# Placement of the sample-state additions (recurrent-state groups 1 to 3) relative to the end of the output-projection stage and the start of the feed-forward stage

A Trainium2 kernel in Tile, reviewed for correctness before it was run.

## The reference

~~~python
import jax, jax.numpy as jnp
from jax import lax
import numpy as np
D_MODEL = 2048
BATCH = 1
SEQ = 256
DEPTH = 1
DEC_BATCH = 1
DEC_SEQ = 32
PAST_LEN = 512
CHUNK = 64
D_POOL = 1024
POOL_WINDOWS = (2, 4, 8, 16)
N_POOL_GROUPS = 4
POOL_GROUP = D_POOL // N_POOL_GROUPS
POOL_HIST = max(POOL_WINDOWS) - 1
D_SSD = 2048
SSD_HEAD_DIM = 64
SSD_HEADS = D_SSD // SSD_HEAD_DIM
SSD_GROUPS = 2
HEADS_PER_GROUP = SSD_HEADS // SSD_GROUPS
D_STATE = 128
SSD_CONV = 4
CONV_DIM = D_SSD + 2 * SSD_GROUPS * D_STATE
D_MIX = D_POOL + D_SSD
D_IN_PROJ = D_POOL + D_SSD + CONV_DIM + SSD_HEADS
D_FF = 5632
FFN_CONV = 3
EPS = 1e-6
kernel_name = "pool_ssd_hybrid_streaming_step"
def rmsnorm(x, g):
    xf = x.astype(jnp.float32)
    y = xf * lax.rsqrt(jnp.mean(xf * xf, axis=-1, keepdims=True) + EPS)
    return (y * g.astype(jnp.float32)).astype(x.dtype)
def causal_dwconv(x, hist, w, b):
    k = w.shape[0]
    s = x.shape[1]
    ext = jnp.concatenate([hist.astype(x.dtype), x], axis=1)
    out = ext[:, 0:s] * w[0]
    for i in range(1, k):
        out = out + ext[:, i:i + s] * w[i]
    return out + b, ext[:, -(k - 1):]
def pool_mixer(u, hist, pos, w_pool, pool_scale):
    s = u.shape[1]
    ext = jnp.concatenate([hist.astype(u.dtype), u], axis=1)
    cs = jnp.cumsum(ext.astype(jnp.float32), axis=1)
    cs = jnp.pad(cs, ((0, 0), (1, 0), (0, 0)))
    end = cs[:, POOL_HIST + 1:]
    means = []
    for gi, w in enumerate(POOL_WINDOWS):
        sl = slice(gi * POOL_GROUP, (gi + 1) * POOL_GROUP)
        start = cs[:, POOL_HIST + 1 - w:POOL_HIST + 1 - w + s, sl]
        cnt = jnp.minimum(pos + 1, w).astype(jnp.float32)[None, :, None]
        means.append((end[..., sl] - start) / cnt)
    mean = jnp.concatenate(means, axis=-1)
    d = (mean - u.astype(jnp.float32)).astype(u.dtype)
    d = d.reshape(u.shape[0], s, N_POOL_GROUPS, POOL_GROUP)
    y = jnp.einsum('bsgc,gcd->bsgd', d, w_pool).reshape(u.shape)
    return y * pool_scale, ext[:, -POOL_HIST:]
def ssd_scan(xh, dt, A, Bm, Cm, D, h0):
    b, s = xh.shape[0], xh.shape[1]
    q = min(CHUNK, s)
    c = s // q
    G, J, P, N = SSD_GROUPS, HEADS_PER_GROUP, SSD_HEAD_DIM, D_STATE
    xc = (xh * dt[..., None]).reshape(b, c, q, G, J, P)
    Bc = Bm.reshape(b, c, q, G, N)
    Cc = Cm.reshape(b, c, q, G, N)
    a = jnp.moveaxis((dt * A).reshape(b, c, q, G, J), 2, -1)
    acum = jnp.cumsum(a, axis=-1)
    diff = acum[..., :, None] - acum[..., None, :]
    causal = jnp.tril(jnp.ones((q, q), dtype=bool))
    lmat = jnp.exp(jnp.where(causal, diff, -jnp.inf))
    cb = jnp.einsum('bclgn,bcsgn->bcgls', Cc, Bc)
    y_diag = jnp.einsum('bcgls,bcgjls,bcsgjp->bclgjp', cb, lmat, xc)
    decay_states = jnp.exp(acum[..., -1:] - acum)
    states = jnp.einsum('bclgn,bcgjl,bclgjp->bcgjpn', Bc, decay_states, xc)
    chunk_decay = jnp.exp(acum[..., -1])
    def step(h, inp):
        dec, st = inp
        return dec[..., None, None] * h + st, h
    h_last, h_prev = lax.scan(step, h0, (jnp.moveaxis(chunk_decay, 1, 0), jnp.moveaxis(states, 1, 0)))
    h_prev = jnp.moveaxis(h_prev, 0, 1)
    y_off = jnp.einsum('bclgn,bcgjpn,bcgjl->bclgjp', Cc, h_prev, jnp.exp(acum))
    y = (y_diag + y_off).reshape(b, s, G, J, P) + D[..., None] * xh
    return y, h_last
def ssd_mixer(z, xbc, dt_raw, conv_hist, h0, conv_w, conv_b, dt_bias, a_log, d_skip, norm_g):
    b, s = z.shape[0], z.shape[1]
    G, J, P, N = SSD_GROUPS, HEADS_PER_GROUP, SSD_HEAD_DIM, D_STATE
    xbc, new_conv = causal_dwconv(xbc, conv_hist, conv_w, conv_b)
    xbc = jax.nn.silu(xbc).astype(jnp.float32)
    xs = xbc[..., :D_SSD].reshape(b, s, G, J, P)
    Bm = xbc[..., D_SSD:D_SSD + G * N].reshape(b, s, G, N)
    Cm = xbc[..., D_SSD + G * N:].reshape(b, s, G, N)
    dt = jax.nn.softplus(dt_raw.astype(jnp.float32) + dt_bias.astype(jnp.float32)).reshape(b, s, G, J)
    A = -jnp.exp(a_log.astype(jnp.float32)).reshape(G, J)
    h0f = h0.astype(jnp.float32).reshape(b, G, J, P, N)
    y, h_last = ssd_scan(xs, dt, A, Bm, Cm, d_skip.astype(jnp.float32).reshape(G, J), h0f)
    y = y * jax.nn.silu(z.astype(jnp.float32)).reshape(b, s, G, J, P)
    yg = y.reshape(b, s, G, J * P)
    yg = yg * lax.rsqrt(jnp.mean(yg * yg, axis=-1, keepdims=True) + EPS)
    yg = yg * norm_g.astype(jnp.float32).reshape(G, J * P)
    y_out = yg.reshape(b, s, D_SSD).astype(z.dtype)
    return y_out, new_conv, h_last.reshape(b, SSD_HEADS, P, N).astype(h0.dtype)
def run_layer(x, pos, hist_pool, hist_sconv, h0, hist_fconv, p):
    xn = rmsnorm(x, p['norm_mix_pre'])
    proj = xn @ p['w_in']
    o1 = D_POOL
    o2 = o1 + D_SSD
    o3 = o2 + CONV_DIM
    u, z, xbc, dt_raw = proj[..., :o1], proj[..., o1:o2], proj[..., o2:o3], proj[..., o3:]
    y_pool, new_pool = pool_mixer(u, hist_pool, pos, p['w_pool'], p['pool_scale'])
    y_ssd, new_sconv, new_h = ssd_mixer(z, xbc, dt_raw, hist_sconv, h0, p['ssd_conv_w'], p['ssd_conv_b'],
                                        p['ssd_dt_bias'], p['ssd_a_log'], p['ssd_d'], p['ssd_norm'])
    mix = jnp.concatenate([y_pool, y_ssd], axis=-1) @ p['w_out']
    x = x + rmsnorm(mix, p['norm_mix_post'])
    hn = rmsnorm(x, p['norm_ffn_pre'])
    up = hn @ p['w_up']
    up, new_fconv = causal_dwconv(up, hist_fconv, p['ffn_conv_w'], p['ffn_conv_b'])
    gate, val = up[..., :D_FF], up[..., D_FF:]
    f = (jax.nn.silu(gate) * val) @ p['w_down']
    x = x + rmsnorm(f, p['norm_ffn_post'])
    return x, new_pool, new_sconv, new_h, new_fconv
def setup_inputs(seed: int = 0) -> dict:
    key = jax.random.key(seed)
    ks = jax.random.split(key, 32)
    f32 = jnp.float32
    nrm = lambda k, shape, sc: jax.random.normal(k, shape, f32) * sc
    gain = lambda k, shape: 1.0 + 0.1 * jax.random.normal(k, shape, f32)
    dt0 = jnp.exp(jax.random.uniform(ks[10], (DEPTH, SSD_HEADS), f32, np.log(1e-3), np.log(1e-1)))
    return {
        "x_prompt": nrm(ks[0], (BATCH, SEQ, D_MODEL), 1.0),
        "x_sample": nrm(ks[1], (DEC_BATCH, DEC_SEQ, D_MODEL), 1.0),
        "cache_pool": nrm(ks[2], (DEPTH, DEC_BATCH, POOL_HIST, D_POOL), 1.0),
        "state_ssd_conv": nrm(ks[3], (DEPTH, DEC_BATCH, SSD_CONV - 1, CONV_DIM), 1.0),
        "state_ssd": nrm(ks[4], (DEPTH, DEC_BATCH, SSD_HEADS, SSD_HEAD_DIM, D_STATE), 0.1),
        "state_ffn_conv": nrm(ks[5], (DEPTH, DEC_BATCH, FFN_CONV - 1, 2 * D_FF), 1.0),
        "norm_mix_pre": gain(ks[6], (DEPTH, D_MODEL)),
        "w_in": nrm(ks[7], (DEPTH, D_MODEL, D_IN_PROJ), D_MODEL ** -0.5),
        "w_pool": nrm(ks[8], (DEPTH, N_POOL_GROUPS, POOL_GROUP, POOL_GROUP), POOL_GROUP ** -0.5),
        "pool_scale": gain(ks[9], (DEPTH, D_POOL)),
        "ssd_conv_w": nrm(ks[11], (DEPTH, SSD_CONV, CONV_DIM), SSD_CONV ** -0.5),
        "ssd_conv_b": nrm(ks[12], (DEPTH, CONV_DIM), 0.02),
        "ssd_dt_bias": dt0 + jnp.log(-jnp.expm1(-dt0)),
        "ssd_a_log": jnp.log(jax.random.uniform(ks[13], (DEPTH, SSD_HEADS), f32, 1.0, 16.0)),
        "ssd_d": gain(ks[14], (DEPTH, SSD_HEADS)),
        "ssd_norm": gain(ks[15], (DEPTH, D_SSD)),
        "w_out": nrm(ks[16], (DEPTH, D_MIX, D_MODEL), D_MIX ** -0.5),
        "norm_mix_post": gain(ks[17], (DEPTH, D_MODEL)),
        "norm_ffn_pre": gain(ks[18], (DEPTH, D_MODEL)),
        "w_up": nrm(ks[19], (DEPTH, D_MODEL, 2 * D_FF), D_MODEL ** -0.5),
        "ffn_conv_w": nrm(ks[20], (DEPTH, FFN_CONV, 2 * D_FF), FFN_CONV ** -0.5),
        "ffn_conv_b": nrm(ks[21], (DEPTH, 2 * D_FF), 0.02),
        "w_down": nrm(ks[22], (DEPTH, D_FF, D_MODEL), D_FF ** -0.5),
        "norm_ffn_post": gain(ks[23], (DEPTH, D_MODEL)),
    }
def reference(x_prompt, x_sample, cache_pool, state_ssd_conv, state_ssd, state_ffn_conv,
              norm_mix_pre, w_in, w_pool, pool_scale, ssd_conv_w, ssd_conv_b, ssd_dt_bias,
              ssd_a_log, ssd_d, ssd_norm, w_out, norm_mix_post, norm_ffn_pre, w_up,
              ffn_conv_w, ffn_conv_b, w_down, norm_ffn_post):
    bp, sp = x_prompt.shape[0], x_prompt.shape[1]
    sd = x_sample.shape[1]
    dtp = x_prompt.dtype
    pos_p = jnp.arange(sp, dtype=jnp.int32)
    pos_s = PAST_LEN + jnp.arange(sd, dtype=jnp.int32)
    zp_pool = jnp.zeros((bp, POOL_HIST, D_POOL), dtp)
    zp_sconv = jnp.zeros((bp, SSD_CONV - 1, CONV_DIM), dtp)
    zp_h = jnp.zeros((bp, SSD_HEADS, SSD_HEAD_DIM, D_STATE), state_ssd.dtype)
    zp_fconv = jnp.zeros((bp, FFN_CONV - 1, 2 * D_FF), dtp)
    xp, xs = x_prompt, x_sample
    pool_p, pool_s, sconv_p, sconv_s, h_p, h_s, fconv_p, fconv_s = [], [], [], [], [], [], [], []
    for l in range(DEPTH):
        p = dict(norm_mix_pre=norm_mix_pre[l], w_in=w_in[l], w_pool=w_pool[l], pool_scale=pool_scale[l],
                 ssd_conv_w=ssd_conv_w[l], ssd_conv_b=ssd_conv_b[l], ssd_dt_bias=ssd_dt_bias[l],
                 ssd_a_log=ssd_a_log[l], ssd_d=ssd_d[l], ssd_norm=ssd_norm[l], w_out=w_out[l],
                 norm_mix_post=norm_mix_post[l], norm_ffn_pre=norm_ffn_pre[l], w_up=w_up[l],
                 ffn_conv_w=ffn_conv_w[l], ffn_conv_b=ffn_conv_b[l], w_down=w_down[l],
                 norm_ffn_post=norm_ffn_post[l])
        xp, a1, a2, a3, a4 = run_layer(xp, pos_p, zp_pool, zp_sconv, zp_h, zp_fconv, p)
        xs, b1, b2, b3, b4 = run_layer(xs, pos_s, cache_pool[l], state_ssd_conv[l], state_ssd[l],
                                       state_ffn_conv[l], p)
        pool_p.append(a1); sconv_p.append(a2); h_p.append(a3); fconv_p.append(a4)
        pool_s.append(b1); sconv_s.append(b2); h_s.append(b3); fconv_s.append(b4)
    return (xp, xs,
            jnp.stack(pool_p), jnp.stack(pool_s),
            jnp.stack(sconv_p), jnp.stack(sconv_s),
            jnp.stack(h_p), jnp.stack(h_s),
            jnp.stack(fconv_p), jnp.stack(fconv_s))
_drawn_inputs = setup_inputs
def setup_inputs(seed=0):
    import zlib
    import numpy as np
    out = dict(_drawn_inputs(seed))
    spreads = {}
    factors = {'ffn_conv_b': 3.462}
    for name, (base, spread) in spreads.items():
        noise = np.random.default_rng([zlib.crc32(name.encode()), seed]).standard_normal(out[name].shape)
        drawn = base * np.exp(spread * noise) if base else spread * noise
        out[name] = __import__('jax').numpy.asarray(drawn.astype(out[name].dtype))
    for name, factor in factors.items():
        out[name] = (out[name] * factor).astype(out[name].dtype)
    return out
~~~

## The kernel before

This version passed the check below.

Parts that the change does not touch are left out, as marked.

~~~python
from contextlib import ExitStack
import concourse.bass as bass
import concourse.tile as tile
from concourse import mybir
from concourse._compat import with_exitstack
from concourse.masks import make_identity
F32 = mybir.dt.float32
F32R = mybir.dt.float32r
AF = mybir.ActivationFunctionType
ALU = mybir.AluOpType
AX = mybir.AxisListType
PSUM = bass.MemoryType.PSUM
DRAM = bass.MemoryType.DRAM
P = 128
TC = {"schedule_with_timeline_sim": True}
D_MODEL = 2048
NP_ = 256
NS = 32
NT = NP_ + NS
D_POOL = 1024
D_SSD = 2048
CONV = 2560
HEADS = 32
D_FF = 5632
EPS = 1e-6
KD = D_MODEL // P
NX = D_SSD // P
NF = D_FF // P
NXC = CONV // P
NU = D_POOL // P
BLK = ((0, P), (P, P), (NP_, NS))
WINDOWS = (2, 4, 8, 16)
HALF = NF // 2
MW = 416
EVAC = 100
SUMS_AFTER = 2
XS_RATE = (0, 0, 1, 0, 1, 0, 1, 0)
Z_RATE = (1, 0, 1, 1, 0, 1, 1, 0)
TAIL = NT - P
NB = 768
CHUNKS = ((0, 1), (1, 1), (2, 1), (3, 1), (4, 1), (5, 1), (6, 2), (8, 2), (10, 2), (12, 2), (14, 2))
BUSY = 14
INPUT = (1, 2, 4, 8, 16)
COLS = (
# ... lines 45 to 48 left out
SUMS_AT = 11
TURN_AT = 13
# ... lines 51 to 73 left out
):
    nc = tc.nc
    act, dve, pool, pe, sp = nc.scalar, nc.vector, nc.gpsimd, nc.tensor, nc.sync
    const = ctx.enter_context(tc.tile_pool(name="const", bufs=1))
    wpool = ctx.enter_context(tc.tile_pool(name="wpool", bufs=4))
    apool = ctx.enter_context(tc.tile_pool(name="apool", bufs=16))
    bpool = ctx.enter_context(tc.tile_pool(name="bpool", bufs=20))
    acc_ps = ctx.enter_context(tc.tile_pool(name="acc_ps", bufs=5, space=PSUM))
    aux_ps = ctx.enter_context(tc.tile_pool(name="aux_ps", bufs=3, space=PSUM))
    dram = ctx.enter_context(tc.tile_pool(name="dram", bufs=1, space=DRAM))
    def aux(shape, name):
        return aux_ps.tile(shape, F32, tag="aux", name=name)
    def atile(name):
        return apool.tile([P, 2, NT], F32R, tag="a", name=name)
    def btile(name):
        return bpool.tile([P, NT], F32, tag="b", name=name)
# ... lines 90 to 102 left out
    def fetch_w(view, kb, nk, c0, nc_):
        raw = wpool.tile([P, nk, nc_], F32, tag="raw", name="raw")
# ... lines 105 to 108 left out
    def split_w(raw, kb, nk, nc_, after=()):
        out = []
        step = min(nk, 1024 // nc_)
        for k in range(0, nk, step):
            n = min(step, nk - k)
            hi = wpool.tile([P, n, nc_], F32R, tag="hi", name="whi")
            lo = wpool.tile([P, n, nc_], F32R, tag="lo", name="wlo")
# ... lines 116 to 127 left out
    def project(view, groups, acts, ksplit, before=None, done=None, spare=(), hold=(), behind=None, wait=()):
        n_all = sum(-(-w // P) for _, w in groups)
        accs = [acc_ps.tile([P, NT], F32, tag="acc", name="acc") for m in range(n_all - len(spare))]
# ... lines 131 to 154 left out
    def blocks_out(d, t, src, pool_, bufs=1):
        s = pool_.tile([P, NT], F32, tag="blocks", bufs=bufs, name="blocks")
# ... lines 157 to 162 left out
    up_ = upool.enter_context(tc.tile_pool(name="upool", bufs=1))
    start = ExitStack()
    xin = start.enter_context(tc.tile_pool(name="xin", bufs=1))
    busy = xin.tile([P, NT], F32R, name="busy")
    pin(dve.memset(busy.bitcast(F32), 1.0))
    win = w_in
    O_Z, O_X = D_POOL, D_POOL + D_SSD
    raws = []
    xg = xin.tile([P, KD * (1 + NT)], F32, name="xg")
# ... lines 172 to 176 left out
    PIECES = (slice(2 * P, 4 * P), slice(4 * P, NB), slice(0, 2 * P))
    def first_load(i):
        kb, n = CHUNKS[i]
        raw = wpool.tile([P, n, NB], F32, tag="raw" if n > 1 else ("hi", "lo")[i % 2], name="raw")
# ... lines 181 to 189 left out
    w_dt = xin.tile([P, KD, HEADS], F32, name="w_dt")
    pin(sp.dma_start(out=w_dt, in_=w_dt_in))
    first_load(9)
    cols = const.tile([P, sum(n for _, n in COLS)], F32, name="cols")
    pin(sp.dma_start(out=cols, in_=cols_in))
    hp = const.tile([HEADS, 3], F32, name="hp")
# ... lines 196 to 200 left out
    ones = const.tile([P, P], F32, name="ones")
    pool.memset(ones, 1.0)
    eps_t = const.tile([P, 1], F32, name="eps_t")
    pool.memset(eps_t, EPS)
    warm = const.tile([P, 1], F32, name="warm")
    pin(act.activation(warm, eps_t, AF.Copy))
    ident = const.tile([P, P], F32, name="ident")
    make_identity(nc, ident)
    tri = const.tile([P, P], F32, name="tri")
# ... lines 210 to 212 left out
    rec = const.tile([P, 16], F32, name="rec")
    for t in range(16):
        pool.memset(rec[:, t : t + 1], 1.0 / (t + 1))
    scan_one = const.tile([HEADS, NT], F32, name="scan_one")
# ... lines 217 to 220 left out
    NE = 4
    ebuf = [const.tile([P, 326], F32, name=f"ebuf{i}") for i in range(NE)]
    ubuf = [up_.tile([P, 350], F32, name=f"ubuf{i}") for i in range(4)]
    xn = []
    first = [aux([P, NT], "acc_x") for _ in range(2)]
    first += [acc_ps.tile([P, NT], F32, tag="acc", name="acc") for _ in range(5)]
# ... lines 227 to 230 left out
    sq2 = xin.tile([P, 2 * NT], F32, name="sq2")
    def prepare(i):
        kb, n = CHUNKS[i]
        raw = raws.pop(0)
        w = xin.tile([P, n, 2 * NB], F32R, tag="w", bufs=3, name="w")
        hi, lo = w[:, :, :NB], w[:, :, NB:]
# ... lines 237 to 266 left out
    def squares(q):
# ... lines 268 to 270 left out
        o = xin.tile([P, 2 * NT], F32, tag="sq", bufs=1, name="sq")
        pin(act.activation(o, src, AF.Square))
        pin(dve.tensor_tensor(sq2, sq2, o, op=ALU.add))
    SQUARES = {4: (0,), 5: (1,), 6: (2,), 7: (3, 4), 8: (5,), 9: (6,), 10: (7,)}
# ... lines 275 to 277 left out
    for i, (kb, n) in enumerate(CHUNKS):
# ... lines 279 to 291 left out
        if i == len(CHUNKS) - 2:
            pin(dve.tensor_tensor(sq2[:, :NT], sq2[:, :NT], sq2[:, NT:], op=ALU.add))
        w = ahead_w.pop(0)
        products = [
            (r, m, k, x) for m in (2, 3, 4, 5, 0, 1) for k in range(n) for r, x in ((0, 0), (0, 1), (1, 0))
# ... lines 297 to 299 left out
        for q, (r, m, k, x) in enumerate(products):
            if i == len(CHUNKS) - 2 and q == 24:
                p_ = aux([P, NT], "prs")
                pin(pe.matmul(p_, ones, sq2[:, :NT], start=True, stop=True))
                rstd = const.tile([P, NT], F32, tag="spread", bufs=3, name="rstd")
# ... lines 305 to 320 left out
    pah = const.tile([P, 5 * NXC], F32, name="pah")
    c0 = 3 * NXC + 3 * KD
    act.activation(pah, cols[:, c0 : c0 + 5 * NXC], AF.Copy, scale=0.5)
    g_ssd = const.tile([P, NX], F32, name="g_ssd")
    act.activation(g_ssd, col["ssd_norm"], AF.Copy, scale=0.5)
    sel = const.tile([HEADS, 2], F32, name="sel")
    pick = const.tile([HEADS, NX], F32, name="pick")
    sel64 = const.tile([HEADS, 2, 64], F32, name="sel64")
# ... lines 329 to 334 left out
    mp = mixer.enter_context(tc.tile_pool(name="mixer", bufs=1))
    sc_stage = const.tile([P, 2, 3, NXC], F32, name="sc_stage")
    np_stage = const.tile([P, 2, 15, NU], F32, name="np_stage")
# ... lines 338 to 352 left out
    def conv_out(i, e, out):
# ... lines 354 to 356 left out
        c = mp.tile([P, 291], F32, tag="conv", bufs=2, name="conv")
# ... lines 358 to 362 left out
        th = mp.tile([P, 291], F32, tag="tanh", bufs=2, name="tanh")
# ... lines 364 to 375 left out
    def pool_window(i, tiles):
# ... lines 377 to 381 left out
        cur, k = u, 1
        while k < w:
            s = next(tiles)
            dve.tensor_tensor(s[:, 2 * k - 1 :], cur[:, 2 * k - 1 : 318], cur[:, k - 1 : 318 - k], op=ALU.add)
# ... lines 386 to 393 left out
    v4 = [mp.tile([HEADS, NT], F32, tag="z", bufs=4, name="v") for _ in range(4)]
# ... lines 395 to 403 left out
    def htile(name, n=NT, tag=None):
        return mp.tile([HEADS, n], F32, tag=tag or name, name=name, bufs={"z": 4}.get(tag, 2) if tag else 1)
# ... lines 406 to 429 left out
    g = mp.tile([HEADS, 4, MW], F32, tag="m", bufs=2, name="g")[:, 0, :]
# ... lines 431 to 439 left out
    g_d = dram.tile([HEADS, MW], F32, name="g_d")
# ... lines 441 to 445 left out
    tok = mp.tile([P, 3, 2, HEADS], F32, name="tok")
    tokd = const.tile([P, 3, HEADS], F32, name="tokd")
# ... lines 448 to 455 left out
    wq = const.tile([P, HEADS], F32, name="wq")
# ... lines 457 to 467 left out
    dcol = const.tile([P, NX + HEADS], F32, name="dcol")
# ... lines 469 to 474 left out
    b_d = dram.tile([NT, 2 * P], F32, name="b_d")
    cbt = mp.tile([P, 2, MW], F32, name="cbt")
# ... lines 477 to 489 left out
    def ssd_first(q):
        gb = mp.tile([P, 4, MW], F32, tag="gb", bufs=2, name="gb")
        pool.dma_start(out=gb, in_=g_d[4 * q : 4 * q + 4, :].unsqueeze(0).broadcast_to([P, 4, MW]))
        h0t = mp.tile([P, 2, P], F32, tag="h0t", bufs=2, name="h0t")
        sp.dma_start(out=h0t.rearrange("p i c -> p (i c)"), in_=state_nq[:, 2 * P * q : 2 * P * (q + 1)])
        ce = mp.tile([P, 4, NS], F32, tag="ce", bufs=2, name="ce")
# ... lines 496 to 500 left out
    def ssd_tokens(q):
        xk = mp.tile([P, 3, 2 * P], F32, tag="xk", bufs=3, name="xk")
# ... lines 503 to 505 left out
    def ssd_quad(q):
# ... lines 507 to 509 left out
        gb, h0t, ce = ready[q]
        xw = tokens.pop(q)
        w = tok[:, :, 1, 4 * q : 4 * q + 4].unsqueeze(3).broadcast_to([P, 3, 4, 64])
        o = xw.rearrange("p b (r q) -> p b r q", r=4)
        dve.tensor_tensor(o, o, w, op=ALU.mult)
        m = mp.tile([P, 4, MW], F32, tag="m", bufs=2, name="m")
# ... lines 516 to 555 left out
    def token_rstd(p_, scale, name):
        o = const.tile([P, 3], F32, tag="trs", bufs=2, name=name)
# ... lines 558 to 570 left out
    def rstd_all(sq, scale, name, pin=False):
# ... lines 572 to 576 left out
        with tc.high_priority(offset=800 if pin else 0):
            o = const.tile([P, NT], F32, tag="spread", bufs=3, name=name)
# ... lines 579 to 581 left out
    def copy_out(p_, pool_, name):
        o = pool_.tile([P, NT], F32, tag="spread", bufs=3, name=name)
        act.activation(o, p_, AF.Copy)
        return o
    def sq_add(accum, src, pool_, first_):
        if first_:
            act.activation(accum, src, AF.Square)
        else:
            q = pool_.tile([P, NT], F32, tag="sq", bufs=2, name="sq")
            act.activation(q, src, AF.Square)
            pool.tensor_tensor(accum, accum, q, op=ALU.add)
    gsum = [mp.tile([P, NT], F32, tag="gsum", bufs=2, name="gsum") for _ in range(2)]
    zs = {}
    def gate_in(t, p_):
        z = mp.tile([P, NT], F32, tag="z", bufs=4, name="z")
# ... lines 597 to 599 left out
    def gate_silu(t):
        th = mp.tile([P, NT], F32, tag="tanh", bufs=2, name="tanh_z")
# ... lines 602 to 615 left out
    xs_d = [dram.tile([NT, 2 * P], F32, name=f"xs_d{q}") for q in range(NX // 2)]
# ... lines 617 to 621 left out
    def run_quads(n):
        for _ in range(n):
            if quads and 2 * quads[0] + 1 < len(xs):
                done[0] = 2 * quads[0] + 1
                ssd_quad(quads.pop(0))
    def run_gates():
        while gates and gates[0] in zs and gates[0] <= done[0]:
            gate_mul(gates.pop(0))
    for i in range(1, NX // 2):
        if XS_RATE[i]:
# ... lines 632 to 656 left out
    for i in (NU - 2, NU - 1):
        rows_ = mp.tile([P, 4, MW], F32, tag="m", bufs=2, name="win_m")
# ... lines 659 to 668 left out
    op_ = outp.enter_context(tc.tile_pool(name="outp", bufs=1))
    uin = {}
    mix = [None] * (NU + NX)
    def pool_tile(i):
        u = u_of[i]
        cur = pool_window(i, (op_.tile([P, 318], F32, tag="win", bufs=3, name="win") for _ in range(4)))
        w = WINDOWS[i // 2]
        d = op_.tile([P, 2, NT], F32R, tag="du", bufs=6, name="dpool")[:, 0, :].bitcast(F32)
        dve.scalar_tensor_tensor(d[:, :NP_], cur[:, 15:271], 1.0 / w, u[:, 15:271], op0=ALU.mult, op1=ALU.subtract)
        dve.scalar_tensor_tensor(d[:, NP_:], cur[:, 286:318], 1.0 / w, u[:, 286:318], op0=ALU.mult, op1=ALU.subtract)
        a = op_.tile([P, 2, NT], F32R, tag="du", bufs=6, name="du")
        split_from(a, d)
        uin[i] = a
    def pool_parts(i):
        a = op_.tile([P, 2, NT], F32R, tag="du", bufs=6, name="du")
# ... lines 684 to 688 left out
    def pool_group(i):
        raw = fetch_w(w_pool, 2 * i, 2, 0, 256)
        wq = split_w(raw, 0, 2, 256)[0]
        for j in range(2):
            o = aux([P, NT], "acc_x") if j else acc_ps.tile([P, NT], F32, tag="acc", name="acc")
# ... lines 694 to 696 left out
            a = op_.tile([P, 2, NT], F32R, name=f"mixp{2 * i + j}")
            split_from(a, o, p_scale[:, 2 * i + j : 2 * i + j + 1])
            mix[2 * i + j] = a
    for n, i in enumerate((2, 1, 0)):
        ps = ups.pop() if n == 0 else project(win, [(256 * i, 256)], xn, K16)
        for j in range(2):
            pool_in(2 * i + j, ps[j])
# ... lines 704 to 719 left out
    xT = op_.tile([P, KD, NT], F32, name="xT2")
    x1 = []
    msum = op_.tile([P, NT], F32, name="msum")
    ones_r = op_.tile([P, P], F32R, name="ones_r")
# ... lines 724 to 726 left out
    def mix_out(p_):
        m = len(x1)
        o = btile("mg")
        if m < KD - 2:
            sq_add(msum, p_, op_, m == 0)
        elif m == KD - 2:
            with tc.high_priority(offset=400):
                q = op_.tile([P, NT], F32, tag="sq", bufs=2, name="sq")
                act.activation(q, p_, AF.Square)
                dve.tensor_tensor(msum, msum, q, op=ALU.add)
        else:
            with tc.high_priority(offset=400):
                lows_ = op_.tile([P, 2, NT], F32R, tag="du", bufs=6, name="mlo")
                last_sq = op_.tile([P, 318], F32, tag="win", bufs=3, name="last_sq")[:, :NT]
                parts = [lows_[:, 0, :], lows_[:, 1, :]]
                for i, q in enumerate((msum, last_sq)):
                    h_ = op_.tile([P, NT], F32R, tag="sq", bufs=2, name="mhi")
                    if i:
                        pin(act.activation(q, p_, AF.Square))
                        pin(dve.tensor_copy(h_, q))
                    else:
                        pin(act.activation(h_, q, AF.Copy))
                    pin(dve.tensor_tensor(parts[i], q, h_.bitcast(F32), op=ALU.subtract))
                    parts.append(h_)
            def sums():
                for i, q in enumerate((2, 0, 3, 1)):
                    pin(pe.matmul(p_m, ones_r, parts[q], start=i == 0, stop=i == 3))
            state_mm(1, *state_ops[1], between=sums)
        act.activation(o, p_, AF.Copy, scale=g_mix_post[:, m : m + 1])
        x1.append(o)
    bt_h, bt_l = (op_.tile([P, 2, 2, P], F32R, name=n) for n in ("bt_h", "bt_l"))
    bt_s = bpool.tile([P, NT], F32R, tag="b", name="bt_s")[:, : 2 * P].rearrange("p (g c) -> p g c", g=2)
    raw_b = op_.tile([P, 2, NT], F32, tag="du", bufs=6, name="raw_b")
    raw_b = raw_b.rearrange("p r c -> p (r c)")[:, : 4 * P].rearrange("p (g b c) -> p g b c", g=2, b=2)
    raw_s = op_.tile([P, 318], F32, tag="win", bufs=3, name="raw_s")[: 3 * NS, : 2 * P]
    for gi in range(2):
        c = slice(gi * P, (gi + 1) * P)
        sp.dma_start(out=raw_b[:, gi], in_=b_d[:NP_, c].rearrange("(b p) c -> p b c", p=P))
    for j in range(3):
        sp.dma_start(out=raw_s[NS * j : NS * (j + 1), :], in_=b_d[NP_:, :])
    act.activation(bt_h, raw_b, AF.Copy)
    dve.tensor_tensor(bt_l, raw_b, bt_h.bitcast(F32), op=ALU.subtract)
    s_ = bt_s.rearrange("p g c -> p (g c)")
    act.activation(s_[: 3 * NS], raw_s, AF.Copy)
    rows_ = slice(2 * NS, 3 * NS)
    dve.tensor_tensor(s_[rows_], raw_s[rows_], s_[rows_].bitcast(F32), op=ALU.subtract)
    def unit(name, ahead_=False):
        t = atile(name) if ahead_ else op_.tile([P, 2, NT], F32R, tag="du", bufs=6, name=name)
        return t.rearrange("p r c -> p (r c)")[:, : 4 * P]
    def state_in(g, ahead_=False):
        xl = [unit("xl", ahead_) for _ in range(2)]
        xh = [unit("xh", ahead_) for _ in range(2)]
        s = unit("xs", ahead_)
        for b in range(2):
            raw = unit("xr").bitcast(F32)
            for i in range(2):
                pool.dma_start(
                    out=raw[:, 2 * P * i : 2 * P * (i + 1)], in_=xs_d[2 * g + i][b * P : (b + 1) * P, :]
                )
            o = raw.rearrange("p (r q) -> p r q", r=8)
            w = tokd[:, b, 8 * g : 8 * g + 8]
            dve.tensor_tensor(o, o, w.unsqueeze(2).broadcast_to([P, 8, 64]), op=ALU.mult)
            act.activation(xh[b], raw, AF.Copy)
            dve.tensor_tensor(xl[b], raw, xh[b].bitcast(F32), op=ALU.subtract)
        for i in range(2):
            c = slice(2 * P * i, 2 * P * (i + 1))
            t = op_.tile([P, 318], F32, tag="win", bufs=3, name="xq")[: 3 * NS, : 2 * P]
            for j in range(3):
                pool.dma_start(out=t[NS * j : NS * (j + 1), :], in_=xs_d[2 * g + i][NP_:, :])
            o = t.rearrange("p (r q) -> p r q", r=4)
            heads = slice(8 * g + 4 * i, 8 * g + 4 * i + 4)
            dve.tensor_tensor(o, o, wq[: 3 * NS, heads].unsqueeze(2).broadcast_to([3 * NS, 4, 64]), op=ALU.mult)
            act.activation(s[: 3 * NS, c], t, AF.Copy)
            r_ = slice(NS, 2 * NS)
            dve.tensor_tensor(s[r_, c], t[r_], s[r_, c].bitcast(F32), op=ALU.subtract)
        return xh, xl, s
    def history(g):
        hs = []
        for i in range(2):
            heads = slice(8 * g + 4 * i, 8 * g + 4 * i + 4)
            h = btile("h")[:, : 2 * P]
            pin((act if g else pool).dma_start(out=h, in_=state_nq[:, 4 * P * g + 2 * P * i : 4 * P * g + 2 * P * (i + 1)]))
            o = h.rearrange("p (r q) -> p r q", r=4)
            w = dcol[:, NX:][:, heads]
            pool.tensor_tensor(o, o, w.unsqueeze(2).broadcast_to([P, 4, 64]), op=ALU.mult)
            hs.append(h)
        return hs
    def state_mm(g, xh, xl, s, between=None):
        gi = g // 2
        st = acc_ps.tile([P, 4 * P], F32, tag="acc", name="pst")
        st_s = aux([P, 4 * P], "pst") if g < 3 else acc_ps.tile([P, 4 * P], F32, tag="acc", name="pst")
        todo = [(bt_h, xh, 0), (bt_h, xl, 0), (bt_l, xh, 0), (bt_h, xh, 1), (bt_h, xl, 1), (bt_l, xh, 1)]
        for i, (w_, x_, b) in enumerate(todo):
            if between and i == 5:
                between()
            pin(pe.matmul(st, w_[:, gi, b, :], x_[b], start=i == 0, stop=i == 5))
        pin(pe.matmul(st_s, bt_s[: 3 * NS, gi, :], s[: 3 * NS], start=True, stop=True))
        if g == 3:
            return [g, st, st_s]
        state_out(g, st, st_s)
    def state_out(g, st, st_s):
        if g:
            ho, ho_s = (op_.tile([P, 2 * NT], F32, tag=f"mixp{2 * g - 2 + i}", bufs=1, name="ho") for i in range(2))
        else:
            ho, ho_s = (unit("ho").bitcast(F32) for _ in range(2))
        ho, ho_s = ho[:, : 4 * P], ho_s[:, : 4 * P]
        for o, s in ((ho, st), (ho_s, st_s)):
            ins = act.activation(o, s, AF.Copy)
            if g == 3:
                pin(ins)
        sp.dma_start(out=new_ssd_p[:, 4 * P * g : 4 * P * (g + 1)], in_=ho)
        if g:
            samples.append((g, ho_s))
        else:
            state_sample(g, ho_s)
    samples = []
    def state_sample(g, ho_s):
        for i, h in enumerate(history(g)):
            c = slice(2 * P * i, 2 * P * (i + 1))
            pool.tensor_tensor(ho_s[:, c], ho_s[:, c], h, op=ALU.add)
        sp.dma_start(out=new_ssd_s[:, 4 * P * g : 4 * P * (g + 1)], in_=ho_s)
    state_ops = {}
    def mix_before(g):
        def hook(kb, n):
            if g == 0 and kb == 0:
                pool_group(1)
                pool_group(0)
        return hook
    for grp in ((0, 1), (2,), (3,), (4,), (5,), (6, 7)):
        project(
            w_out, [(256 * c, 256) for c in grp], mix, [(8, 8), (16, 8), (0, 8)],
            mix_before(grp[0]), lambda m, p_: mix_out(p_),
        )
        if grp[0] == 2:
            state_mm(0, *state_in(0))
        elif grp[0] == 4:
            state_ops[1] = state_in(1)
        elif grp[0] == 5:
            state_ops[2] = state_in(2, True)
            state_ops[3] = state_in(3, True)
        if grp[0] == 0:
            sp.dma_start(out=xT.rearrange("p k n -> p (k n)"), in_=x_g[:, KD:])
            sp.dma_start(out=new_sconv, in_=sc_stage.rearrange("p s r t -> p (s r t)"))
        if grp[0] == 2:
            sp.dma_start(out=new_pool, in_=np_stage.rearrange("p s r t -> p (s r t)"))
    rm = const.tile([P, NT], F32, tag="spread", bufs=3, name="rm")
    tc.keep_in_program_order(act.activation(rm, p_m, AF.Sqrt, bias=eps_t, scale=1.0 / D_MODEL))
    tc.keep_in_program_order(dve.reciprocal(rm, rm))
    for g in (2, 3):
        still = state_mm(g, *state_ops[g])
    up_acc = [aux([P, NT], "acc_x") for _ in range(2)]
    hn = []
    late = []
    xsum = msum
    squares = {}
    for s in range(KD + 2):
        if s < KD:
            tc.keep_in_program_order(dve.tensor_tensor(x1[s], x1[s], rm, op=ALU.mult))
            tc.keep_in_program_order(dve.tensor_tensor(x1[s], x1[s], xT[:, s, :], op=ALU.add))
        if 0 <= s - 1 < KD:
            t = s - 1
            a = atile("hn")
            hi = act.activation(a[:, 0, :], x1[t], AF.Copy, scale=g_ffn_pre[:, t : t + 1])
            lo = dve.scalar_tensor_tensor(
                a[:, 1, :], x1[t], g_ffn_pre[:, t : t + 1], a[:, 0, :].bitcast(F32),
                op0=ALU.mult, op1=ALU.subtract,
            )
            tc.keep_in_program_order(lo)
            if t == 0:
                late.extend((hi, lo))
            q = xsum if t == 0 else op_.tile([P, NT], F32, tag="sq", bufs=2, name="sq")
            act.activation(q, x1[t], AF.Square)
            squares[t] = q
            hn.append(a)
            if t == 1:
                state_out(*still)
        if 0 < s - 2:
            tc.keep_in_program_order(dve.tensor_tensor(xsum, xsum, squares.pop(s - 2), op=ALU.add))
    for g, o in samples:
        state_sample(g, o)
    norm_2 = []
    x1d = dram.tile([NT, D_MODEL], F32, name="x1d")
    outp.close()
    upool.close()
    ffn = ExitStack()
    fp = ffn.enter_context(tc.tile_pool(name="ffn", bufs=1))
    fc_stage = fp.tile([P, 2, 2, 2 * NF], F32, name="fc_stage")
    nconv = [0]
    def fconv(i, p_):
        e = ebuf[nconv[0] % NE]
        nconv[0] += 1
        pool.tensor_copy(e[:, 258:260], hist_f[:, :, i])
        r2 = norm_2[0]
        with tc.high_priority(offset=EVAC):
            dve.tensor_tensor(e[:, 2:258], p_[:, :NP_], r2[:, :NP_], op=ALU.mult)
            dve.tensor_tensor(e[:, 260:292], p_[:, NP_:], r2[:, NP_:], op=ALU.mult)
        pool.tensor_copy(
            fc_stage[:, :, :, i], e[:, 256:324].rearrange("p (s c) -> p s c", c=34)[:, :, 0:2]
        )
        c = fp.tile([P, 290], F32, tag="fc", bufs=6, name="fc")
        act.activation(c, e[:, 0:290], AF.Identity, bias=col["f_b"][:, i : i + 1], scale=f_w[:, 0, i : i + 1])
        for r_ in range(1, 3):
            dve.scalar_tensor_tensor(c, e[:, r_ : r_ + 290], f_w[:, r_, i : i + 1], c, op0=ALU.mult, op1=ALU.add)
        return c
    f = []
    def finish_pair(cg, cv):
        act.activation(cg, cg, AF.Silu)
        fr = fp.tile([P, NT], F32, tag="fr", bufs=2, name="fr")
        dve.tensor_tensor(fr[:, :NP_], cg[:, :NP_], cv[:, :NP_], op=ALU.mult)
        dve.tensor_tensor(fr[:, NP_:], cg[:, 258:], cv[:, 258:], op=ALU.mult)
        a = fp.tile([P, 2, NT], F32R, tag="fa", bufs=23, name="fa")
        split_from(a, fr)
        f.append(a)
    conv_ = {}
    def up(tiles, spare=()):
        each = [(kind, j0 + i) for kind, j0, n in tiles for i in range(n)]
        waiting = []
        def out(m, p_):
            waiting.append((each[m], p_))
            if not norm_2 and m == SUMS_AFTER:
                norm_2.append(rstd_all(xsum, 1.0 / D_MODEL, "r2", pin=True))
            while norm_2 and waiting:
                (kind, j), p_ = waiting.pop(0)
                conv_[kind, j] = fconv(kind * NF + j, p_)
        project(
            w_up, [(kind * D_FF + j * P, n * P) for kind, j, n in tiles], hn,
            [(0, 4), (4, 4), (8, 4), (12, 4)] if spare else K16, done=out, spare=spare,
            hold=tuple(late) if spare else (), behind=sums_at if spare else None,
        )
    def up_half(lo_, hi_):
        for j in range(lo_, hi_, 2):
            if j == 0:
                up(((0, 0, 2), (1, 0, 2), (0, 2, 2), (1, 2, 1)), up_acc)
            else:
                if j != 2:
                    up(((0, j, 2),))
                up(((1, j, 2),) if j != 2 else ((1, 3, 1),))
                for t in range(j - 2, j) if j <= KD else ():
                    blocks_out(x1d, t, x1[t], fp)
            for q in range(j, j + 2):
                finish_pair(conv_.pop((0, q)), conv_.pop((1, q)))
    part = []
    up_half(0, HALF)
    for m in range(0, KD, 2):
        for p_ in project(w_down[:, :, 0:HALF, :], [(m * P, 256)], f[:HALF], [(0, 8), (8, 8), (16, 6)]):
            o = btile("part")
            act.activation(o, p_, AF.Copy)
            part.append(o)
    up_half(HALF, NF)
    sp.dma_start(out=new_fconv, in_=fc_stage.rearrange("p s r t -> p (s r t)"))
    f2 = f[HALF:]
    fsum = fp.tile([P, NT], F32, tag="fc", bufs=6, name="fsum")
    tc.keep_in_program_order(act.activation(warm, eps_t, AF.Sqrt))
    xr = []
    for q in range(4):
        for b in range(2):
            t = apool.tile([P, 512], F32, tag="a", name="xr")
            sp.dma_start(out=t, in_=x1d[b * P : (b + 1) * P, 512 * q : 512 * (q + 1)])
            xr.append(t)
    xr_s = apool.tile([P, 512], F32, tag="a", name="xr_s")
    for q in range(4):
        sp.dma_start(out=xr_s[NS * q : NS * (q + 1), :], in_=x1d[NP_:NT, 512 * q : 512 * (q + 1)])
    ft = [apool.tile([P, 512], F32, tag="a", name="ft") for _ in range(6)]
    ft_s = apool.tile([P, 512], F32, tag="a", name="ft_s")
    p_f0 = aux([P, 1], "psum_f0")
    p_f = aux([P, 2], "psum_f")
    fd = dram.tile([NT, D_MODEL], F32, name="fd")
    def to_tokens(t):
        blocks_out(fd, t, part[t], fp)
        q, n = t // 4, (t % 4 + 1) * P
        if t % 4 == 3 or t == KD - 3:
            c = slice(512 * q, 512 * q + n)
            for b in range(2):
                sp.dma_start(out=ft[2 * q + b][:, :n], in_=fd[b * P : (b + 1) * P, c])
            sp.dma_start(out=ft_s[NS * q : NS * (q + 1), :n], in_=fd[NP_:NT, c])
    def other_sums(sq, first_):
        pin(pe.matmul(p_f[:, 0:1], sq[:, P:NP_], ones[:, 0:1], start=first_, stop=False, skip_group_check=True))
        for q in range(4):
            pin(pe.matmul(
                p_f[NS * q : NS * q + NS, 1:2], sq[:, NP_:], ones[:, 0:1],
                start=False, stop=not first_ and q == 3, skip_group_check=True,
            ))
    def factors(src, bias, n, name):
        o = const.tile([P, 2], F32, tag="trs", bufs=2, name=name)[:, :n]
        pin(act.activation(o, src, AF.Sqrt, bias=bias, scale=1.0 / D_MODEL))
        pin(dve.reciprocal(o, o))
        return o
    def down_out(t, p_):
        dve.tensor_tensor(part[t], part[t], p_, op=ALU.add)
        sq_add(fsum, part[t], fp, t == 0)
        act.activation(part[t], part[t], AF.Copy, scale=g_ffn_post[:, t : t + 1])
    n_tok = [0]
    for m in range(0, KD - 2, 2):
        def hook(kb, n):
            if m and kb == 16:
                while n_tok[0] < m:
                    to_tokens(n_tok[0])
                    n_tok[0] += 1
        project(
            w_down[:, :, HALF:, :], [(m * P, 256)], f2, [(0, 8), (8, 8), (16, 6)], hook,
            lambda j, p_: down_out(m + j, p_),
        )
    A, B = KD - 2, KD - 1
    K22 = [(0, 8), (8, 8), (16, 6)]
    C1, C0 = slice(P, NT), slice(0, P)
    raws = [fetch_w(w_down[:, :, HALF:, :], kb, n, A * P, 256) for kb, n in K22]
    parts = []
    for (kb, n), raw in zip(K22, raws):
        for k in range(0, n, 4):
            m = min(4, n - k)
            if len(parts) < 4:
                hi = wpool.tile([P, m, 256], F32R, tag="hi", name="whi")
                lo = wpool.tile([P, m, 256], F32R, tag="lo", name="wlo")
            else:
                rest = wpool.tile([P, 2, 4, 256], F32R, tag="raw", name="wlast")
                hi, lo = rest[:, 0, :m], rest[:, 1, :m]
            act.activation(hi, raw[:, k : k + m, :], AF.Copy)
            dve.tensor_tensor(lo, raw[:, k : k + m, :], hi.bitcast(F32), op=ALU.subtract)
            parts.append([(kb + k + i, hi[:, i, :], lo[:, i, :]) for i in range(m)])
    late_ = wpool.tile([P, 6 * P], F32, tag="raw", name="late")
    ft.append(late_[:, : 4 * P])
    g_row = late_[:, 4 * P :]
    sp.dma_start(out=g_row, in_=norm_ffn_post[:, A * P :].broadcast_to([P, 2 * P]))
    ft.append(bpool.tile([P, NT], F32, tag="b", name="ft3"))
    p_1 = [acc_ps.tile([P, P + 2 * TAIL], F32, tag="acc", name="acc") for t in (A, B)]
    p_0 = acc_ps.tile([P, 2 * P], F32, tag="acc", name="acc_t")
    last = acc_ps.tile([P, 4 * P], F32, tag="acc", name="pft")
    last_s = aux([P, 2 * P], "pft")
    def add_to(t, c, p_):
        return pin(dve.tensor_tensor(part[t][:, c], part[t][:, c], p_, op=ALU.add))
    def turn(t):
        c = slice((t - A) * P, (t - A + 1) * P)
        pin(pe.transpose(last[:, 2 * P + c.start : 2 * P + c.stop], part[t][:, P:NP_], ident))
        pin(pe.matmul(last_s[P - NS :, c], part[t][:, NP_:], ident, start=True, stop=True))
    for n_, part_ in enumerate(parts):
        for i, t in enumerate((A, B)):
            for k, hi, lo in part_:
                c, end = slice(i * P, (i + 1) * P), k == HALF - 1
                both = p_1[i][:, P:].rearrange("p (r c) -> p r c", r=2)
                pin(pe.matmul(both, hi[:, c], f2[k][:, :, C1], start=k == 0, stop=end, skip_group_check=True))
                pin(pe.matmul(p_1[i][:, :NT], lo[:, c], f2[k][:, 0, :], start=False, stop=end, skip_group_check=True))
        if n_ == 1:
            to_tokens(KD - 4)
            to_tokens(KD - 3)
        if n_ == 2:
            other_sums(fsum, True)
            pin(pe.matmul(p_f0, fsum[:, C0], ones[:, 0:1], start=True, stop=True))
    bias_0 = fp.tile([P, 1], F32, name="bias_0")
    pin(dve.tensor_scalar(bias_0, p_f0, 1.0 / D_MODEL, EPS, op0=ALU.mult, op1=ALU.add))
    sq = [fp.tile([P, NT], F32, tag="fr", bufs=2, name="fsq") for t in (A, B)]
    for i, t in enumerate((A, B)):
        for x in (P, NT):
            add_to(t, C1, p_1[i][:, x : x + TAIL])
        pin(act.activation(sq[i][:, C1], part[t][:, C1], AF.Square))
    pin(act.activation(last[:, : 2 * P], ft[7][:, : 2 * P], AF.Copy))
    for i, t in enumerate((A, B)):
        add_to(t, C0, p_1[i][:, C0])
    pin(dve.tensor_tensor(sq[0][:, C1], sq[0][:, C1], sq[1][:, C1], op=ALU.add))
    for t in (A, B):
        pin(act.activation(part[t][:, C1], part[t][:, C1], AF.Copy, scale=g_ffn_post[:, t : t + 1]))
    for k, hi, lo in sum(parts, []):
        for x in range(2):
            pin(pe.matmul(
                p_0, f2[k][:, x, C0], hi, start=k + x == 0, stop=k == HALF - 1 and x == 1, skip_group_check=True
            ))
        if k == SUMS_AT:
            other_sums(sq[0], False)
            rf = factors(p_f, eps_t, 2, "rf1")
        if k == TURN_AT:
            turn(A)
            turn(B)
            pin(act.activation(ft_s[P - NS :, 2 * P :], last_s[P - NS :, :], AF.Copy))
            for i, t in enumerate((A, B)):
                pin(pe.matmul(
                    p_0[:, i * P : (i + 1) * P], part[t][:, C0], ident, start=False, stop=False, skip_group_check=True
                ))
    def y_out(q, b, rf):
        x = xr[2 * q + b]
        f_ = last if (q, b) == (3, 1) else ft[2 * q + b]
        pin(dve.scalar_tensor_tensor(x, f_, rf, x, op0=ALU.mult, op1=ALU.add))
        pin(sp.dma_start(out=y_prompt[0][b * P : (b + 1) * P, 512 * q : 512 * (q + 1)], in_=x))
    for q in range(3):
        y_out(q, 1, rf[:, 0:1])
    pin(dve.scalar_tensor_tensor(xr_s, ft_s, rf[:, 1:2], xr_s, op0=ALU.mult, op1=ALU.add))
    for q in range(4):
        pin((act if q % 2 else sp).dma_start(
            out=y_sample[0][:, 512 * q : 512 * (q + 1)], in_=xr_s[NS * q : NS * (q + 1), :]
        ))
    y_out(3, 1, rf[:, 0:1])
    sum_0 = fp.tile([P, 1], F32, name="sum_0")
    sq_0 = fp.tile([P, 290], F32, tag="fc", bufs=6, name="sq_0")
    pin(act.activation(sq_0[:, : 2 * P], p_0, AF.Square, accum_out=sum_0))
    pin(dve.tensor_tensor(ft[6][:, 2 * P :], p_0, g_row, op=ALU.mult))
    p_y = acc_ps.tile([P, 512], F32, tag="acc", name="py_")
    pin(pe.matmul(p_y, ident, xr[0], start=True, stop=False))
    rf = factors(sum_0, bias_0, 1, "rf0")
    diag = fp.tile([P, P], F32, tag="fc", bufs=6, name="diag")
    pin(act.activation(diag, ident, AF.Copy, scale=rf[:, 0:1]))
    pin(pe.matmul(p_y, diag, ft[0], start=False, stop=True))
    pin(act.activation(xr[0], p_y, AF.Copy))
    y_out(1, 0, rf[:, 0:1])
    y_out(2, 0, rf[:, 0:1])
    pin(act.dma_start(out=y_prompt[0][0:P, 0:512], in_=xr[0]))
    y_out(3, 0, rf[:, 0:1])
    ffn.close()
_OUTS = [
    (1, 256, 2048), (1, 32, 2048), (P, 2 * 15 * NU), (P, 2 * 3 * NXC),
    (P, D_SSD), (P, D_SSD), (P, 2 * 2 * 2 * NF),
]
def _laid_out(v, np):
    def on_partitions(a):
        a = a.reshape(-1, a.shape[-1] // P, P)
        return a.transpose(2, 0, 1).reshape(P, -1)
# ... lines 1140 to 1162 left out
def kernel(**inputs):
# ... lines 1164 to 1168 left out
    for name, a in _laid_out({n: _np.asarray(a) for n, a in inputs.items()}, _np).items():
        a = _np.ascontiguousarray(a)
        arrays[f"in_{name}"] = a
        args.append(nc.dram_tensor(f"in_{name}", a.shape, mybir.dt.from_np(a.dtype), kind="ExternalInput").ap())
    for i, shape in enumerate(_OUTS):
        args.append(nc.dram_tensor(f"out_{i}", shape, F32, kind="ExternalOutput").ap())
# ... lines 1175 to 1184 left out
~~~

## The change

The last three groups of the sample stream's new recurrent state each need the decayed old state loaded, scaled and added, and the sum stored. The change takes this work out of the gap between the mixer norm and the feed-forward layer, and issues it inside the feed-forward up-projection, after the second block of column tiles. The early feed-forward convolutions and the norm then no longer compete with it on GpSimd and the DMA queues. The arithmetic and the destinations are unchanged.

~~~diff
--- before.py
+++ after.py
@@ -901,10 +901,8 @@
             if t == 1:
                 state_out(*still)
         if 0 < s - 2:
             tc.keep_in_program_order(dve.tensor_tensor(xsum, xsum, squares.pop(s - 2), op=ALU.add))
-    for g, o in samples:
-        state_sample(g, o)
     norm_2 = []
     x1d = dram.tile([NT, D_MODEL], F32, name="x1d")
     outp.close()
     upool.close()
@@ -960,8 +958,10 @@
             else:
                 if j != 2:
                     up(((0, j, 2),))
                 up(((1, j, 2),) if j != 2 else ((1, 3, 1),))
+                while samples:
+                    state_sample(*samples.pop(0))
                 for t in range(j - 2, j) if j <= KD else ():
                     blocks_out(x1d, t, x1[t], fp)
             for q in range(j, j + 2):
                 finish_pair(conv_.pop((0, q)), conv_.pop((1, q)))
~~~

## The check

The check is the build for the chip, then a run in the instruction-level simulator with its race detector on. The run must end, and the outputs must be finite and agree with the reference within bounds. The ways it can end:

A. it passes
B. a data race: two accesses to the same memory (SBUF, PSUM or DRAM) that nothing orders, a PSUM bank conflict among them
C. a semaphore race: a wait that different increments can meet, or an increment or clear that is not ordered with a wait and can change what the wait sees
D. deadlock or hang: instructions wait on each other for ever, whether the build finds the cycle, the simulator stops, or the run times out
E. NaN or inf turns up in an output or on the way
F. wrong values: finite, but they differ from the reference by more than the check allows
G. a read of memory that was never written or still holds another tile's data, or an access out of bounds
H. the build refuses the kernel: no space, an operand or instruction that the hardware rules do not allow, or a check of the builder such as low-precision accumulation
I. the chip stops the program with an error

## The review, before the run

**What moved.** `state_sample(g, ho_s)` for g = 1, 2, 3 used to be traced before `outp.close()`. It is now traced in `up_half`, at j = 2, after `up(((1, 3, 1),))`.

**Trip count.** `samples` receives three entries: g = 1 from the `state_mm` inside `mix_out`, g = 2 from the loop over (2, 3), and g = 3 from `state_out(*still)` at t == 1. All are appended before `up_half(0, HALF)`. With HALF = 22, the `else` branch first runs at j = 2, and `while samples` drains the list there. No group is lost or done twice. The `new_ssd_s` columns are written once per group; g = 0 keeps its own path.

**Least trusted place: `ho_s` outlives its pool.** It comes from `op_.tile([P, 2 * NT], F32, tag=f"mixp{2 * g - 2 + i}", ...)`, and `outp.close()` now precedes its last reader and writer. The feed-forward pool may be laid over those bytes.

The passing version already does this once. `xsum = msum` is an `op_` tile, and `rstd_all(xsum, ...)` reads it inside `up`, after the close. So an access after the close is not refused as such. A tile's release is generated after tracing and depends on all its accessors, so the late add and store count too. A feed-forward tile placed over `ho_s` then waits for the store of `new_ssd_s`.

**Can that wait close a cycle?** Feed-forward tiles written before the moved code are `fc_stage`, the `fc` tiles of eight convolutions, two `fr` and two `fa`.

`state_sample` needs `state_nq`, `dcol` (a const tile), `h` from `bpool` and `ho_s`. None of these comes from `fp`, so there is no data cycle, and the scheduler may issue the additions ahead of blocked `fp` writes.

The remaining edge is `pin(... act.dma_start(out=h ...))`. If it only orders marked ACT instructions, its predecessors are the g == 3 copies and the norm, which are free of `fp`. If it ordered the load behind every earlier ACT instruction, including `act.activation(c, ...)`, a cycle would, with waits on single tiles, need an early `fp` tile over mixp1, 3 or 5.

A rough layout argues against that overlap:
- `upool` is 5.6 KB, `win` is 3.8 KB and `du` is 13.8 KB, so the mixp tiles start near 23 KB.
- `fc_stage` (1.4 KB), `fc` (7 KB), `fr` (2.3 KB) and the first two `fa` slots (4.6 KB) end near 16 KB.

Hidden lines and tag order make this an estimate. A wait on the whole pool rather than on single tiles would spoil it under the strict reading of `pin`.

**`bpool` slots.** There are 20: sixteen hold `x1`, leaving four. `bt_s` frees its slot after the last state matmul. Each group takes two `h` slots and returns them after the add, so six `h` tiles fit. First-write order is unchanged: x1, `h`, then `part`. No `x1` tile has to be freed first.

**Ordering on `ho_s`.** The ACT copy writes it, GpSimd adds in place, and the SP DMA reads it, all through the tile's access history. The first `part` tile comes much later.

**Engine rules.** GpSimd touches only SBUF here. PSUM was already evacuated in `state_out`, so no bank's lifetime changes.

**DMA.** The loads go through ACT and the stores through SP, both plain copies to disjoint columns. `blocks_out(x1d, ...)` uses other buffers.

**Numerics and shapes.** The operands are the same, `h` is [P, 256], and `c` slices 256 of the 512 columns. The values do not change.

**Uninitialised reads.** `ho_s[:, : 4 * P]` is fully written by the copy before it is used.

Chances: A 60%, B 6%, C 1%, D 18%, E 1%, F 2%, G 6%, H 5%, I 1%.

Forecast: A

## The result

The version deadlocked.

~~~text
DeadlockException: Deadlock detected!
Tile whi_6974 (needed by I-6976, InstActivation from kernel.py::120) is waiting for a slot of tag 'hi' of pool 'wpool' (bufs=4); all of that tag's slots are held by whi_6814, whi_6818, whi_6872, whi_6876.
Tile acc_6811 (needed by I-6834, InstMatmult from kernel.py::125) is waiting for a slot of tag 'acc' (without tag= or offset=, a tile's tag is its name) of pool 'acc_ps' (bufs=5); all of that tag's slots are held by acc_6046, acc_6554, acc_6676, acc_6677, acc_6810.
Tile raw_7266 (needed by I-7267, InstDMACopy from kernel.py::107) is waiting for a slot of tag 'raw' (without tag= or offset=, a tile's tag is its name) of pool 'wpool' (bufs=4); all of that tag's slots are held by raw_6972, raw_7030, raw_7106, raw_7164.
If the tiles on a line above must be live at the same time, raise bufs= for their tag or give some of them another tag.
  line 1175, in kernel: with tile.TileContext(nc, **TC) as tc:
~~~

## The repair

A later version passed the same check. Against the failing version:

~~~diff
--- before.py
+++ after.py
@@ -794,29 +794,29 @@
             for j in range(3):
                 pool.dma_start(out=t[NS * j : NS * (j + 1), :], in_=xs_d[2 * g + i][NP_:, :])
             o = t.rearrange("p (r q) -> p r q", r=4)
             heads = slice(8 * g + 4 * i, 8 * g + 4 * i + 4)
             dve.tensor_tensor(o, o, wq[: 3 * NS, heads].unsqueeze(2).broadcast_to([3 * NS, 4, 64]), op=ALU.mult)
             act.activation(s[: 3 * NS, c], t, AF.Copy)
             r_ = slice(NS, 2 * NS)
             dve.tensor_tensor(s[r_, c], t[r_], s[r_, c].bitcast(F32), op=ALU.subtract)
         return xh, xl, s
+    hd = dram.tile([P, D_SSD], F32, name="hd")
     def history(g):
-        hs = []
         for i in range(2):
             heads = slice(8 * g + 4 * i, 8 * g + 4 * i + 4)
+            c = slice(4 * P * g + 2 * P * i, 4 * P * g + 2 * P * (i + 1))
             h = btile("h")[:, : 2 * P]
-            pin((act if g else pool).dma_start(out=h, in_=state_nq[:, 4 * P * g + 2 * P * i : 4 * P * g + 2 * P * (i + 1)]))
+            pool.dma_start(out=h, in_=state_nq[:, c])
             o = h.rearrange("p (r q) -> p r q", r=4)
             w = dcol[:, NX:][:, heads]
-            pool.tensor_tensor(o, o, w.unsqueeze(2).broadcast_to([P, 4, 64]), op=ALU.mult)
-            hs.append(h)
-        return hs
+            dve.tensor_tensor(o, o, w.unsqueeze(2).broadcast_to([P, 4, 64]), op=ALU.mult)
+            sp.dma_start(out=hd[:, c], in_=h)
     def state_mm(g, xh, xl, s, between=None):
         gi = g // 2
         st = acc_ps.tile([P, 4 * P], F32, tag="acc", name="pst")
         st_s = aux([P, 4 * P], "pst") if g < 3 else acc_ps.tile([P, 4 * P], F32, tag="acc", name="pst")
         todo = [(bt_h, xh, 0), (bt_h, xl, 0), (bt_l, xh, 0), (bt_h, xh, 1), (bt_h, xl, 1), (bt_l, xh, 1)]
         for i, (w_, x_, b) in enumerate(todo):
             if between and i == 5:
                 between()
             pin(pe.matmul(st, w_[:, gi, b, :], x_[b], start=i == 0, stop=i == 5))
@@ -828,41 +828,36 @@
         if g:
             ho, ho_s = (op_.tile([P, 2 * NT], F32, tag=f"mixp{2 * g - 2 + i}", bufs=1, name="ho") for i in range(2))
         else:
             ho, ho_s = (unit("ho").bitcast(F32) for _ in range(2))
         ho, ho_s = ho[:, : 4 * P], ho_s[:, : 4 * P]
         for o, s in ((ho, st), (ho_s, st_s)):
             ins = act.activation(o, s, AF.Copy)
             if g == 3:
                 pin(ins)
-        sp.dma_start(out=new_ssd_p[:, 4 * P * g : 4 * P * (g + 1)], in_=ho)
-        if g:
-            samples.append((g, ho_s))
-        else:
-            state_sample(g, ho_s)
-    samples = []
-    def state_sample(g, ho_s):
-        for i, h in enumerate(history(g)):
-            c = slice(2 * P * i, 2 * P * (i + 1))
-            pool.tensor_tensor(ho_s[:, c], ho_s[:, c], h, op=ALU.add)
-        sp.dma_start(out=new_ssd_s[:, 4 * P * g : 4 * P * (g + 1)], in_=ho_s)
+        c = slice(4 * P * g, 4 * P * (g + 1))
+        sp.dma_start(out=new_ssd_p[:, c], in_=ho)
+        pool.dma_start(out=ho_s, in_=hd[:, c], accum_op=ALU.add)
+        sp.dma_start(out=new_ssd_s[:, c], in_=ho_s)
     state_ops = {}
     def mix_before(g):
         def hook(kb, n):
             if g == 0 and kb == 0:
                 pool_group(1)
                 pool_group(0)
         return hook
     for grp in ((0, 1), (2,), (3,), (4,), (5,), (6, 7)):
         project(
             w_out, [(256 * c, 256) for c in grp], mix, [(8, 8), (16, 8), (0, 8)],
             mix_before(grp[0]), lambda m, p_: mix_out(p_),
         )
+        if 2 <= grp[0] < 6:
+            history(grp[0] - 2)
         if grp[0] == 2:
             state_mm(0, *state_in(0))
         elif grp[0] == 4:
             state_ops[1] = state_in(1)
         elif grp[0] == 5:
             state_ops[2] = state_in(2, True)
             state_ops[3] = state_in(3, True)
         if grp[0] == 0:
             sp.dma_start(out=xT.rearrange("p k n -> p (k n)"), in_=x_g[:, KD:])
@@ -953,20 +948,18 @@
         )
     def up_half(lo_, hi_):
         for j in range(lo_, hi_, 2):
             if j == 0:
                 up(((0, 0, 2), (1, 0, 2), (0, 2, 2), (1, 2, 1)), up_acc)
             else:
                 if j != 2:
                     up(((0, j, 2),))
                 up(((1, j, 2),) if j != 2 else ((1, 3, 1),))
-                while samples:
-                    state_sample(*samples.pop(0))
                 for t in range(j - 2, j) if j <= KD else ():
                     blocks_out(x1d, t, x1[t], fp)
             for q in range(j, j + 2):
                 finish_pair(conv_.pop((0, q)), conv_.pop((1, q)))
     part = []
     up_half(0, HALF)
     for m in range(0, KD, 2):
         for p_ in project(w_down[:, :, 0:HALF, :], [(m * P, 256)], f[:HALF], [(0, 8), (8, 8), (16, 6)]):
             o = btile("part")
~~~

## Which parts matter

Each of these was run through the same check:

- only the part of the repair at lines 860 to 860 (from `if grp[0] == 2:`) of the failing version: deadlocked, as before
- only the part of the repair at lines 962 to 963 (from `while samples:`) of the failing version: produced NaN or inf ("output 0 (1, 256, 2048): relative error 3.078e-06 (under 2e-2 is asked for); farthest at (0, 120, 511): 0.6318903565406799 for 0.6319296956062317 / output 1 (1, 32, 2048): relative error 3.968e-06 (under 2e-2 is asked for); farthest at (0, 7, 733): -1.4549591541290283 for -1.4550089836120605 / output 2 (1, 1, 15, 1024): relative error 2.919e-06 (under 2e-2 is asked for); farthest at (0, 0, 7, 355): 3.7879154682159424 for 3.7879388332366943")
- the repair without its part at lines 860 to 860 (from `if grp[0] == 2:`) of the failing version: produced NaN or inf ("NonfiniteError: hd_4164 has 65536 nan elements, 100%")

## Why

**Root.** The fault is the late call `while samples:` / `state_sample(*samples.pop(0))`, placed after `outp.close()` and after the first tiles of the feed-forward pool `fp`.

**Code order.**
1. `state_out` writes `ho_s`, a tile of `op_`, for groups 1 to 3.
2. `outp.close()` gives up the pool, and `fp` is opened afterwards.
3. The j == 0 call of `up` traces seven `fconv` calls, and `up(((1, 3, 1),))` an eighth. Each writes `fc_stage` and a new `c`, both tiles of `fp`.
4. Only then does `state_sample` read, update and store `ho_s`.

A tile is released after its last accessor. The waiter (`fp`'s first writes) therefore stands before the instructions that let the holder (`ho_s`) go. Before the change, every access to `ho_s` came ahead of `outp.close()` and of any `fp` tile.

**From there to the message.** If no `c` can be written, `fconv` can move only four accumulators, because `NE = 4` and each `ebuf` stays in use until its convolution has read it.
- The j == 0 call has seven columns: five `acc` tiles and the two of `up_acc`. With the spares last in order, which the lines left out decide, three columns remain, one of them an `acc`.
- Next come one `acc` from `up(((1, 3, 1),))`, two from `up(((0, j, 2),))` at j = 4, and the first of two from `up(((1, j, 2),))`.
- That is 1 + 1 + 2 + 1 = 5, the whole tag. The sixth has to wait.

The printed numbers fit this: acc_6046 alone, acc_6554 alone, acc_6676 with acc_6677, and acc_6810 with the waiting acc_6811. The match is an inference.

The other two lines follow from it. whi_6814, whi_6818, whi_6872 and whi_6876 are numbered after acc_6811. They are presumably weights for products that cannot start, and whi_6974, later again, waits for them. raw_7266 waits behind raw tiles not yet split. On this account all three printed lines are victims; the message names neither `ho_s` nor any tile of `fp`.

**What closes the cycle.** Waiting on a later instruction is fatal only if that instruction is held behind the waiter. The likely edge is `pin((act if g else pool).dma_start(out=h, ...))`. If it is kept in place on ACT behind `act.activation(c, e[:, 0:290], ...)`, then `c` waits for `ho_s`, `ho_s` for the add, the add for `h`, and `h` for `c`. The definition of `pin` is left out. It is also not shown whether `fp` waits for single tiles or for the whole closed pool.

**Repair.** Deleting the two late lines alone removes the deadlock: that run built and ran, then failed on NaN. By the code, the columns of `new_ssd_s` for groups 1 to 3 were then never stored. Adding only the early `history` call left the deadlock.

The remaining lines supply the lost work. `history` puts the decayed state in `hd`. `state_out` adds it with an accumulating DMA and stores it at once, so in code order `ho_s` is finished before `outp.close()`. The repair without the `history` call did not deadlock but found 65536 NaN in `hd`, which is 128 × 512, one group's slice. This is a cure. It also drops the pinned ACT load and moves the multiply to VectorE; neither was run alone. Putting the loop back before `outp.close()` restores the version that passed.

## On a chip

The build found the deadlock, so no program reached the simulator or a chip. Nothing shown says what a chip would do; this rests on the tool message alone.

## The review in hindsight

The review picked the right place and described the cycle through the pinned load, then argued it away and gave D 18%.

The precedent, "The passing version already does this once.", was true, and it bears out what the review drew from it: an access after the close is not refused as such. It says nothing about a cycle. `xsum` is indeed read after the close, but by `rstd_all` at `m == SUMS_AFTER`. `while norm_2 and waiting` lets no `fconv` run before that, so this read precedes every `fp` tile. The moved additions come after eight `fconv` calls. Comparing the two positions would have shown that the precedent does not carry over.

The wrong step was "A rough layout argues against that overlap". It assumed where the pools' tiles lie and that waits go tile by tile. No line shown settles either, and the review itself noted that a whole-pool wait with a strict `pin` would spoil it. A wait from an early instruction to a late one, closed only by a guessed layout, was not a closed suspicion.

It also did not follow what a blocked `c` would do. Four `ebuf` tiles and five `acc` slots are in the code, and they show the up-projection stopping within its next few calls.

## What to carry to other kernels

When work is moved past the close of a pool, list the first writes of the next pool's tiles and check that every access to the old pool's tiles still comes before them in code order. An access after the close that precedes those writes is no precedent for one that follows them. Pay special heed when the moved work contains an instruction kept in program order. The tiles named in a deadlock message may all be downstream victims, so count back through the slots to the first consumer that stopped.
